# A change to a kernel

A Trainium2 kernel in raw Bass. Each change is traced through the code before it is run; then its result is given, and at the end why.

## The inputs

From the reference program:

~~~python
D_MODEL = 1024
BATCH = 1
SEQ = 256
DEPTH = 2
D_SSM = D_MODEL // 2
SSM_GROUP = 16
SSM_GROUPS = D_SSM // SSM_GROUP
SSM_STATE = 64
DT_MIN = 1e-3
DT_MAX = 1e-1
D_ATTN = D_MODEL - D_SSM
HEAD_DIM = 64
N_HEADS = D_ATTN // HEAD_DIM
MOBA_BLOCK = 256
MOBA_TOPK = 3
Q_CHUNK = 32
REL_BUCKETS = 32
REL_MAX_DIST = 128
CONV_WIDTH = 31
D_CONV = D_MODEL
FFN_HIDDEN = 2816
FFN_CONV_WIDTH = 3
N_EVEN = (DEPTH + 1) // 2
N_ODD = DEPTH // 2
EPS = 1e-6
_first_inputs = first_inputs
_narrow_inputs = first_inputs
GRID_W = 64
CTX_LEN = 256
N_MIXERS = 2
N_MLA = (DEPTH + 1) // 2
N_HYENA = DEPTH // 2
MLA_HEADS = 16
QK_NOPE = 64
QK_ROPE = 32
QK_DIM = QK_NOPE + QK_ROPE
V_HEAD = 64
Q_LORA = 512
KV_LORA = 256
ROPE_THETA = 10000.0
Q_BLOCK = 128
HY_BANDS = 16
HY_POS_DIM = 1 + 2 * HY_BANDS
HY_FILTER_HIDDEN = 64
HY_DECAY_SLOW = math.log(100.0) / 1.5
HY_DECAY_FAST = math.log(100.0) / 0.3
HY_FILTER_INIT = 0.02
D_FF = 2816
F32 = jnp.float32
_drawn_inputs = setup_inputs
def setup_inputs(seed=0):
    out = dict(first_inputs(seed))
    for name, value in second_inputs(seed + 1).items():
        if name != "x":
            out[name + "_2"] = value
    return out
def setup_inputs(seed=0):
    import zlib
    import numpy as np
    out = dict(_drawn_inputs(seed))
    spreads = {}
    factors = {'ctx_2': 8.0,
     'c_ctx_2': 8.0,
     'mod_b_2': 8.0,
     'norm_mix_g_2': 8.0,
     'norm_ffn_g_2': 22.964,
     'mla_w_dq_2': 8.0,
     'mla_g_q_2': 8.0,
     'mla_w_uq_2': 8.0,
     'mla_w_dkv_2': 6.514,
     'mla_g_kv_2': 8.0,
     'mla_w_uk_2': 8.0,
     'mla_w_uv_2': 6.418,
     'mla_w_o_2': 6.906,
     'hy_b_in_2': 8.0,
     'hy_conv_b_2': 8.0,
     'hy_f_b1_2': 4.041,
     'hy_f_freq1_2': 8.0,
     'hy_f_b2_2': 3.249,
     'hy_f_freq2_2': 8.0,
     'hy_decay_2': 4.539,
     'hy_b_out_2': 64.0,
     'ffn_conv_b_2': 61.019}
    for name, (base, spread) in spreads.items():
        noise = np.random.default_rng([zlib.crc32(name.encode()), seed]).standard_normal(out[name].shape)
        drawn = base * np.exp(spread * noise) if base else spread * noise
        out[name] = jnp.asarray(drawn.astype(out[name].dtype))
    for name, factor in factors.items():
        out[name] = (out[name] * factor).astype(out[name].dtype)
    return out
~~~

## The kernel

This version passes the check below. Parts that the changes do not touch are left out, as marked.

~~~python
import math
from contextlib import ExitStack
import numpy as np
import concourse.bass as bass
from concourse import mybir
F32 = mybir.dt.float32
F32R = mybir.dt.float32r
BF16 = mybir.dt.bfloat16
ALU = mybir.AluOpType
ACT = mybir.ActivationFunctionType
AX_X = mybir.AxisListType.X
P = 128
T = 256
D = 1024
DT = D // P
F = 2816
FT = F // P
# ... lines 18 to 20 left out
SSM_G, SSM_H, SSM_P = 32, 16, 64
ST = SSM_G * SSM_P // P
# ... lines 23 to 27 left out
NOPE, ROPE, VH = 64, 32, 64
# ... lines 29 to 51 left out
def consts():
    t = np.arange(T)
    ident = np.eye(P, dtype=np.float32)
    half = ROPE // 2
# ... lines 56 to 98 left out
def weight_chunks(w):
# ... lines 100 to 105 left out
    for name, n in STREAM:
# ... lines 107 to 111 left out
        for c in range(n):
            if name == "glu":
                yield tiled(w["ssm_glu_w"][0])
            elif name == "cm_in":
                yield columns_of(w["cm_w_in"][0], (c % 2) * 4 + c // 2, 256)
            elif name == "dkv":
                yield tiled((dkv[:, :KVL], rotary)[c])
            elif name == "uq":
                yield tiled((uq[:, 8 * c:8 * c + 8, :NOPE] if c < 2 else uq[:, :, NOPE:]).reshape(QL, 512))
            elif name == "ukv":
                yield tiled(w[("mla_w_uk_2", "mla_w_uv_2")[c]][0])
            elif name == "hy_in":
                yield columns_of(w["hy_w_in_2"][0], HY[c], 256)
            else:
                key = {"ab_in": "ab_w_in", "ab_out": "ab_w_out", "cm_out": "cm_w_out", "dq": "mla_w_dq_2", "mla_out": "mla_w_o_2",
                       "hy_out": "hy_w_out_2"}[name]
                yield columns_of(w[key][0], c, 256)
def laid_out(w):
# ... lines 130 to 135 left out
    steps = np.repeat(w["ssm_log_dt"].reshape(ST, 2, 1), SSM_P, 2).reshape(ST, P)
    out["par"] = np.concatenate([steps if n == "log_dt" else w[n].reshape(-1, P) for n, _ in PAR]).T
# ... lines 138 to 155 left out
        self.sem, self.n = sem, 0
# ... lines 157 to 160 left out
def build(nc, A, out):
    with ExitStack() as ctx:
        def sb(name, shape, dt=F32):
            return ctx.enter_context(nc.sbuf_tensor(name, shape, dt))
        names = {}
        def sem(name):
            if name not in names:
                names[name] = ctx.enter_context(nc.semaphore(name))
            return names[name]
        raw = [sb(f"raw{i}", [P, CHUNK]) for i in range(SLOTS)]
# ... lines 171 to 177 stand in the diff
        par = sb("par", [P, PAR_ROWS])
        mod = sb("mod", [P, 5, 48])
        silu_c = sb("silu_c", [P, 24])
        gains = sb("gains", [P, 2, DT])
        std, rstd = sb("std", [P, T]), sb("rstd", [P, T])
        ident = sb("ident_sb", [P, P])
        ones = sb("ones", [P, P])
        zeros = sb("zeros", [P, 512], BF16)
        eps = sb("eps", [P, 1])
        ARENA = 20992
        arena = sb("arena", [P, ARENA])
        def at(off, *shape):
            n = int(np.prod(shape))
            assert off + n <= ARENA, (off, shape)
            v = arena[:, off:off + n]
            if len(shape) == 2:
                v = v.rearrange("p (a b) -> p a b", a=shape[0])
            if len(shape) == 3:
                v = v.rearrange("p (a b c) -> p a b c", a=shape[0], b=shape[1])
            return v
        HALF = DT // 2 * MOD_COLS
        START_SLOTS = 3
        mod_acc = [at(START_SLOTS * HALF + i * 2 * MOD_COLS, 2, MOD_COLS) for i in range(3)]
# ... lines 201 to 206 stand in the diff
        u_t, q_t, k_t = (at(4 * T * i, UT, T) for i in range(3))
        v_tok = at(3 * 4 * T, 2, HEADS * HD)
        PREP = 4 * 4 * T
# ... lines 210 to 221 left out
        padded = at(FREE, DT, T + TAPS - 1)
        sig = at(FREE + DT * (T + TAPS - 1), 2, T)
        mean = at(FREE + DT * (T + TAPS - 1) + 512, T)
# ... lines 225 to 236 left out
        ctx_t = at(FREE + 2048, DT, T)
# ... lines 238 to 253 left out
        hy_cols = sb("hy_cols", [P, 6])
        cols_ = sb("cols", [P, 23, 16])
        small = sb("small", [P, 32])
        g1b = sb("g1b", [P, DT])
        hy_window = hf[:].rearrange("p (a b) c -> p a (b c)", a=2)
        hy_fwd, hy_bwd = at(15360, D), at(16384, D)
        hy_tmp = at(11264 + 2 * T, T)[0:HY_HID, :]
        def mla_s(h, t):
            return hf[:].rearrange("p (a t b) c -> p a t (b c)", a=2, t=2)[:, h % 2, t, :]
        def mla_p(h):
# ... lines 264 to 270 stand in the diff
        Q = {}
        def chunks(name, n):
            Q[name] = sum(k for _, k in stream)
            stream.append((name, n))
        for _name, _count in STREAM:
            chunks(_name, _count)
        LAST_FFN = 3
# ... lines 278 to 280 left out
        hi_done, lo_done, chunk_done = sem("hi_done"), sem("lo_done"), sem("chunk_done")
# ... lines 282 to 285 left out
        for m in range(2 * 4 * MOD_BLOCKS):
# ... lines 287 to 289 left out
            two = late or stage == 3
            buf, landed = ((late_mod_w if late else mla_mod_w, mla_mod_landed) if two else (mod_w, mod_landed))
            key = (two, j % n)
# ... lines 293 to 300 left out
        def ffn_columns(f):
            if f < 2:
                return Q[f"ffn{f}"], [COL["ffn_dw_w"] + (3 * f + t) * FT for t in range(3)], None, COL["ffn_dw_b"] + f * FT, None
            w, b = COL["ffn_conv_w_2"] + (f - 2) * 6 * FT, COL["ffn_conv_b_2"] + (f - 2) * 2 * FT
            return Q[f"ffn{f}"], [w + 2 * t * FT + FT for t in range(3)], [w + 2 * t * FT for t in range(3)], b + FT, b
        def steps_before(f, s):
            return not isinstance(s, int) or f + s > 0
        block = ctx.enter_context(nc.Block())
        def column(name, k=0):
            return lambda t, n=1: par[:, COL[name] + 8 * k + t:COL[name] + 8 * k + t + n]
        def norm_of(src, g, l=None, sh=0, kt=DT, width=D, parts=(h_hi, h_lo)):
            return dict(src=src, kt=kt, width=width, g=g, l=l, sh=sh, parts=parts)
        q_parts = (h_hi[:, 0:QL // P, :], h_lo[:, 0:QL // P, :])
# ... lines 314 to 339 left out
        def _(sp):
            def load(q, i=None):
                s = q % SLOTS
                more = 0 if i is None else 6 * i
                if q >= SLOTS:
                    sp.wait_ge(hi_done, q - SLOTS + 1 + more)
                    sp.wait_ge(lo_done, q - SLOTS + 1 + more)
                src = A["stream"][bass.ds(q + more, 1)].rearrange("o p n -> (o p) n")
                sp.dma_start(raw[s][:], src).then_inc(raw_landed[s], 16)
            def load_mod(m, i=None):
                more = 0 if i is None else 6 * i
                buf, landed, _, n = MOD_HALF[m]
                if m >= n:
                    sp.wait_ge(sem("mod_used"), m - n + 1 + more)
                src = A["mod_stream"][bass.ds(m + more, 1)].rearrange("o p (k n) -> (o p) k n", k=DT // 2)
                sp.dma_start(buf, src).then_inc(landed, 16)
# ... lines 356 to 414 left out
            for name in ("dq", "dkv"):
                load_plain(name)
                if name == "dq":
                    sp.wait_ge(sem("mod_used"), 2 * MB[4])
                    sp.dma_start(ctx_t, A["ctx_t"].rearrange("p (k t) -> p k t", k=DT)).then_inc(sem("ctx_landed"), 16)
                    for n, dst in (("rope_cos", rope_cos), ("rope_sin", rope_sin), ("turn", turn_w)):
                        sp.dma_start(dst, A[n]).then_inc(sem("rope_landed"), 16)
# ... lines 422 to 434 left out
            for n, dst in (("dft", dft), ("idft", idft)):
                sp.dma_start(dst, A[n].rearrange("p (a b t) -> p a b t", a=2, b=2)).then_inc(sem("hy_landed"), 16)
# ... lines 437 to 449 left out
        def _(pool):
# ... lines 451 to 475 left out
            for j in range(ST):
# ... lines 477 to 485 left out
                nc.gpsimd.tensor_tensor(s_[:, 1, :], back_a[:, 1, :], back_b[:, 0, :], ALU.add).then_inc(sem("state_ready"), 1)
# ... lines 487 to 490 left out
        def _(act):
            nxt = [0]
            def hi(q, i=None):
                s = q % SLOTS
                act.wait_ge(raw_landed[s], LANDED[q] + (0 if i is None else 32 * i))
                if q >= SLOTS:
                    act.wait_ge(chunk_done, q - SLOTS + 1 + (0 if i is None else 6 * i))
                nc.scalar.activation(w_hi[s][:], raw[s][:], ACT.Copy).then_inc(hi_done, 1)
# ... lines 499 to 502 left out
            def square(n, p):
                nc.scalar.activation(tiles_of(sq, p), tiles_of(NORMS[n]["src"], p), ACT.Square).then_inc(sem("sq_ready"), 1)
# ... lines 505 to 556 left out
            for c in range(8):
                q = Q["ab_in"] + c
                act.wait_ge(chunk_done, q + 1)
                src = bank[4 + (FILL["ab_in"] + c) % 2][:].rearrange("p (a b) -> p a b", a=2)
                if c < 6:
                    dst = (u_t, q_t, k_t)[c // 2][:, (c % 2) * 2:(c % 2) * 2 + 2, :]
                else:
                    dst = v_tok[:, :, (c - 6) * 256:(c - 5) * 256]
# ... lines 565 to 567 left out
                nc.scalar.activation(dst, src, ACT.Copy).then_inc(bank_free, 1)
                hi_upto(q + 3)
            pT = [hf[:, 4 + 2 * i:6 + 2 * i, :] for i in range(2)]
            for h in range(HEADS):
# ... lines 572 to 578 left out
                nc.scalar.activation(pT[h % 2], bank[6][:].rearrange("p (a b) -> p a b", a=2), ACT.Copy).then_inc(sem("probs_t"), 1)
                act.wait_ge(sem("head_done"), h + 1)
                r = 64 * (h % 2)
                nc.scalar.activation(q_t[r:r + 64, h // 2, :], bank[7][r:r + 64, 0:T], ACT.Copy).then_inc(sem("att_out"), 1)
            act.wait_ge(sem("att_out"), HEADS)
            for p in range(2):
                nc.scalar.activation(tiles_of(h_hi, 2 + p), tiles_of(q_t, p), ACT.Copy).then_inc(sem("part_hi"), 1)
            for n in range(UT):
                act.wait_ge(sem("y_ready"), n + 1)
                nc.scalar.activation(y_ssm[:, n, :], y_ssm[:, n, :], ACT.Gelu_apprx_tanh).then_inc(sem("gelu_done"), 1)
                if n % 2:
                    act.wait_ge(sem("gelu_done"), n + 1)
                    nc.scalar.activation(tiles_of(a_hi, n // 2), tiles_of(y_ssm, n // 2), ACT.Copy).then_inc(sem("part_hi"), 1)
            q = Q["glu"]
            act.wait_ge(chunk_done, q + 1)
            for n in range(UT):
                c0 = COL["ssm_glu_b"] + n
                ins = nc.scalar.activation(u_t[:, n, :], half(4 + n // 2, n % 2), ACT.Sigmoid, bias=par[:, c0:c0 + 1])
                if n % 2:
                    ins.then_inc(bank_free, 1)
            for p in range(2):
                act.wait_ge(sem("ssm_out"), p + 1)
                nc.scalar.activation(tiles_of(h_hi, p), tiles_of(u_t, p), ACT.Copy).then_inc(sem("part_hi"), 1)
            hi_upto(q + 3)
            projection_norm("ab_out", 1)
            def filter_hidden(n):
                act.wait_ge(sem("hy_angle"), n + 1)
                nc.scalar.activation(hid[n], angle[0], ACT.Sin).then_inc(sem("hy_hid"), 1)
            def ffn(f):
                last, two = f == LAST_FFN, f >= 2
                q0, wb, wu, bb, bu_ = ffn_columns(f)
                center = 1 if two else 2
                done = f * (FT // 2)
# ... lines 612 to 630 stand in the diff
                    act.wait_ge(sem("conv_done"), steps + 1)
                    nc.scalar.activation(gate_s, gate_c, ACT.Silu).then_inc(sem("silu_ready"), 1)
                    yield
                    act.wait_ge(sem("act_ready"), steps + 1)
                    nc.scalar.activation(slot_hi(q), act_f, ACT.Copy)\
                        .then_inc(sem("act_hi"), 1)
                    yield
                def slot_hi(q):
                    k = 2 * (((q - q0 + 1) // 3) % 2)
                    return a_hi[:, k:k + 2, :]
                def run(s, q, nq, i=None):
                    g = step(s, q, i)
                    for k in range(3):
                        next(g)
                        if nq + k < NQ or i is not None:
                            hi(nq + k, i)
                g = step(0, q0)
                next(g)
                hi(q0 + 3)
# ... lines 650 to 657 stand in the diff
                    turns = 5
                with act.Fori(0, turns) as i:
                    run(2 * i + 1, q0 + 2, q0 + 5, i)
# ... lines 661 to 667 left out
            for p in range(4):
                q, fill = Q["cm_in"] + 2 * p, FILL["cm_in"] + 2 * p
                hi_upto(q + 3)
                act.wait_ge(chunk_done, q + 2)
                if p:
                    act.wait_ge(bank_free, fill)
                for e in range(2):
                    c0 = COL["cm_b_in"] + DT + 2 * p + e
                    ins = nc.scalar.activation(sig[:, e, :], half(4 + (fill + 1) % 2, e), ACT.Sigmoid, bias=par[:, c0:c0 + 1])
                ins.then_inc(sem("sig_ready"), 1)
                hi_upto(q + 4)
                for e in range(2):
                    for t in range(PE_TAPS):
# ... lines 681 to 683 left out
                        nc.scalar.activation(diag[n], ident[:], ACT.Copy, scale=par[:, c0:c0 + 1]).then_inc(sem("diag_ready"), 1)
# ... lines 685 to 701 left out
            def evacuate(name, n, dst):
                fill = FILL[name] + n
                nc.scalar.activation(dst, bank[4 + fill % 2][:].rearrange("p (a b) -> p a b", a=2), ACT.Copy).then_inc(bank_free, 1)
# ... lines 705 to 709 left out
            for c in range(2):
                act.wait_ge(chunk_done, Q["dq"] + c + 1)
# ... lines 712 to 716 left out
            act.wait_ge(chunk_done, Q["dkv"] + 1)
# ... lines 718 to 721 left out
            act.wait_ge(chunk_done, Q["dkv"] + 2)
# ... lines 723 to 738 left out
            for c in range(3):
                act.wait_ge(chunk_done, Q["uq"] + c + 1)
# ... lines 741 to 751 left out
            def kv_ready(n):
                if n % 8 == 7:
                    act.wait_ge(chunk_done, Q["ukv"] + n // 8 + 1)
# ... lines 755 to 780 left out
            def mla_result(h):
                act.wait_ge(sem("mla_head"), h + 1)
                r = 64 * (h % 2)
                nc.scalar.activation(q_head[r:r + 64, h - h % 2, :], bank[7][r:r + 64, 0:T], ACT.Copy).then_inc(sem("mla_out"), 1)
                if h % 4 == 3:
                    act.wait_ge(sem("mla_out"), h + 1)
                    nc.scalar.activation(tiles_of(h_hi, h // 4), attended(h // 4), ACT.Copy).then_inc(sem("part_hi"), 1)
            mla_exp(0)
            for h in range(MH):
                for t in range(2):
                    k = 8 * (h % 2) + 4 * t
                    act.wait_ge(sem("mla_recip"), 2 * h + t + 1)
                    ins = nc.scalar.activation(mla_s(h, t), mla_s(h, t), ACT.Copy, scale=small[:, k + 3:k + 4])
# ... lines 794 to 799 left out
                for e in range(2):
                    ins = nc.scalar.activation(mla_p(h)[:, 2 * e:2 * e + 2, :], bank[4 + e][:].rearrange("p (a b) -> p a b", a=2), ACT.Copy)
                ins.then_inc(sem("mla_probs_t"), 1)
                if h:
                    mla_result(h - 1)
            mla_result(MH - 1)
            projection_norm("mla_out", 11)
# ... lines 807 to 812 stand in the diff
                if j >= 2:
                    act.wait_ge(sem("hy_conv"), j - 1)
                for e in range(2):
                    c0 = COL["hy_b_in_2"] + 2 * c + e
                    ins = nc.scalar.activation(z_b[j % 2][:, e, :], half(4 + fill % 2, e), ACT.Identity, bias=par[:, c0:c0 + 1])
# ... lines 818 to 826 left out
                if j in HY_FILTER:
                    n = HY_FILTER.index(j)
                    act.wait_ge(sem("filter_done"), n + 1)
                    for part, dst in enumerate((f_re, f_im)):
                        for ft in range(2):
                            ins = nc.scalar.activation(dst[:, ft, 512 * n:512 * n + 512], bank[2 * part + ft][:], ACT.Copy)
                    ins.then_inc(sem("filter_ready"), 1)
                if j in HY_TURN:
                    n = HY_TURN.index(j)
                    act.wait_ge(sem("v_turned"), n + 1)
                    nc.scalar.activation(hy_v[:, :, 256 * n:256 * n + 256], bank[6 + n % 2][:].rearrange("p (a b) -> p a b", a=2), ACT.Copy)\
                        .then_inc(sem("hy_v_ready"), 1)
            for p in range(4):
                act.wait_ge(sem("hy_y_ready"), p + 1)
                nc.scalar.activation(tiles_of(h_hi, p), z_c[:, DT + 2 * p:DT + 2 * p + 2, :], ACT.Copy).then_inc(sem("part_hi"), 1)
# ... lines 842 to 845 left out
        def _(dve):
# ... lines 847 to 850 left out
            def lo(q, i=None):
                s = q % SLOTS
                dve.wait_ge(hi_done, q + 1 + (0 if i is None else 6 * i))
# ... lines 854 to 861 left out
            def mod_block(b, c0, i=None, merge=False):
                per = 0 if i is None else i
# ... lines 864 to 888 left out
                if merge:
                    chain_wait(last[1])
                    nc.vector.tensor_tensor(acc[:, 0, :], acc[:, 0, :], acc[:, 1, :], ALU.add).then_inc(sem("mod_used"), 1)
            more = [0]
            def chain_wait(n):
                dve.wait_ge(chain.sem, n + more[0])
# ... lines 895 to 902 left out
            def reduce_angle(dst, src, tmp):
                two_pi = 2 * np.pi
                hi_ = 6.28125
# ... lines 906 to 975 left out
                        ins = nc.vector.scalar_tensor_tensor(hf[:, k, :], v["src"][:, k, :], gain(k), rstd[:], ALU.mult, ALU.mult)
# ... lines 977 to 1021 left out
            def y_out(n):
                c0 = COL["ssm_d"] + n
                dve.wait_ge(sem("ssm_y_done"), 4 * n + 4)
                nc.vector.scalar_tensor_tensor(y_ssm[:, n, :], u_t[:, n, :], par[:, c0:c0 + 1], bank[4 + n % 2][:, 0:T],
                                               ALU.mult, ALU.add).then_inc(sem("y_ready"), 1)
            def head(h):
# ... lines 1028 to 1034 left out
                nc.vector.scalar_tensor_tensor(s, bank[3][:].rearrange("p (a b) -> p a b", a=2), HD ** -0.5,
                                               sq[:, 2 * (h % 4):2 * (h % 4) + 2, :], ALU.mult, ALU.add).then_inc(sem("scores_used"), 1)
# ... lines 1037 to 1049 left out
            def part_lower(n, dst, src, up):
                dve.wait_ge(sem("part_hi"), n)
                nc.vector.tensor_tensor(dst, src, up.bitcast(F32), ALU.subtract).then_inc(sem("part_ready"), 1)
            for p, n in enumerate(PART["attention"]):
                part_lower(n, tiles_of(h_lo, 2 + p), tiles_of(q_t, p), tiles_of(h_hi, 2 + p))
# ... lines 1055 to 1059 left out
            for p, n in enumerate(PART["ssm"]):
                part_lower(n, tiles_of(h_lo, p), tiles_of(u_t, p), tiles_of(h_hi, p))
            lo_upto(Q["glu"] + 3)
            def add_to_x(name, l, g):
                for c in range(4):
                    dve.wait_ge(chunk_done, Q[name] + c + 1)
                    for e in range(2):
                        k = 2 * c + e
                        ins = nc.vector.scalar_tensor_tensor(x[:, k, :], half(4 + (FILL[name] + c) % 2, e), mod[:, l, g + k:g + k + 1],
                                                             x[:, k, :], ALU.mult, ALU.add)
# ... lines 1070 to 1075 left out
            def filter_angle(n):
                dve.wait_ge(sem("hy_mlp"), n + 1)
                if n:
                    dve.wait_ge(sem("hy_hid"), 1)
                link(nc.vector.tensor_scalar(angle[1], bank[6][0:HY_HID, 0:T], hy_cols[0:HY_HID, 2 * n:2 * n + 1],
                                             hy_cols[0:HY_HID, 2 * n + 1:2 * n + 2], ALU.add, ALU.mult))
                reduce_angle(angle[0], angle[1], hy_tmp).then_inc(sem("hy_angle"), 1)
            def ffn(f, l, b0, c0):
                last, two = f == LAST_FFN, f >= 2
                q0, wb, wu, _, _ = ffn_columns(f)
                done = f * (FT // 2)
                def taps(dst, b, w, s):
                    n = [None, None]
                    shifts = ((0, 1), (2, -1)) if two else ((1, 1), (0, 2))
                    for k, (tap, d) in enumerate(shifts):
# ... lines 1091 to 1097 stand in the diff
                    return ins
# ... lines 1099 to 1115 stand in the diff
                    yield
                    dve.wait_ge(sem("act_hi"), steps + 1)
                    k = 2 * (((q - q0 + 1) // 3) % 2)
                    nc.vector.tensor_tensor(a_lo[:, k:k + 2, :], act_f, a_hi[:, k:k + 2, :].bitcast(F32), ALU.subtract)\
                        .then_inc(sem("act_lo"), 1)
                    yield
                def run(s, q, nq, i, blocks):
# ... lines 1123 to 1128 stand in the diff
                            mod_block(b0 + blocks[k], c0, i, merge=True)
                g = step(0, q0)
                next(g)
                lo(q0 + 3)
# ... lines 1133 to 1140 stand in the diff
                with dve.Fori(0, turns) as i:
                    more[0] = per_turn * i
                    run(2 * i + 1, q0 + 2, q0 + 5, i, {0: 0, 2: 1})
                    run(2 * i + 2, q0 + 5, q0 + 8, i, {0: 2})
                assert chain.n - start == per_turn, (chain.n - start, per_turn)
                chain.n = start + turns * per_turn
                more[0] = 0
# ... lines 1148 to 1151 left out
                if b0 is not None:
                    mod_block(b0 + 15, c0, merge=True)
                for k in range(DT):
                    if k < DT - 2:
                        dve.wait_ge(sem("down_done"), 3 * f + k // 2 + 1)
                    else:
                        dve.wait_ge(chunk_done, q0 + 33)
                    ins = nc.vector.scalar_tensor_tensor(x[:, k, :], half(k // 2, k % 2), mod[:, l, 40 + k:41 + k], x[:, k, :],
                                                         ALU.mult, ALU.add)
                    if k % 2:
                        ins.then_inc(sem("x_ready"), 1)
                if b0 is not None:
# ... lines 1164 to 1169 left out
            def bias_to_x(name, l):
                link(nc.vector.tensor_tensor(g1b[:], mod[:, l, 16:24], columns(name), ALU.mult))
                for k in range(DT):
                    ins = nc.vector.tensor_scalar(x[:, k, :], x[:, k, :], g1b[:, k:k + 1], None, ALU.add)
# ... lines 1174 to 1183 left out
            def add_taps(p):
                dve.wait_ge(sem("diag_used"), 2 * PE_TAPS * (p + 1))
                h_ = hf[:, 2 * p:2 * p + 2, :]
                nc.vector.tensor_tensor(h_, h_, bank[p % 3][:].rearrange("p (a b) -> p a b", a=2), ALU.add).then_inc(sem("conv_out"), 1)
            for p in range(4):
# ... lines 1189 to 1191 left out
                for e in range(2):
                    k = 2 * p + e
                    c0 = COL["cm_b_in"] + k
                    ins = nc.vector.scalar_tensor_tensor(padded[:, k, TAPS - 1:], half(4 + fill % 2, e), par[:, c0:c0 + 1], sig[:, e, :],
                                                         ALU.add, ALU.mult)
# ... lines 1197 to 1231 left out
            for p in range(4):
                dve.wait_ge(sem("ln_silu"), p + 1)
                link(nc.vector.tensor_copy(tiles_of(h_hi, p), tiles_of(hf, p)))
                nc.vector.tensor_tensor(tiles_of(h_lo, p), tiles_of(hf, p), tiles_of(h_hi, p).bitcast(F32), ALU.subtract).then_inc(sem("h_ready"), 1)
            dve.wait_ge(sem("ctx_mod_done"), CTX_BLOCKS)
            link(nc.vector.tensor_tensor(mod[:, 2, 0:16], bank[3][:, 0:16], par[:, COL["mod_b_2"]:COL["mod_b_2"] + 16], ALU.add))
# ... lines 1238 to 1255 left out
            nc.vector.tensor_tensor(k_pe[:, 1, :], k_pe[:, 1, :], q_p[:, 0, :], ALU.add).then_inc(sem("k_pe_ready"), 1)
# ... lines 1257 to 1268 left out
            nc.vector.tensor_tensor(q_p, q_p, q_raw, ALU.add).then_inc(sem("q_pe_ready"), 1)
# ... lines 1270 to 1277 left out
            def mla_lower(p):
                part_lower(PART["mla_out"][p], tiles_of(h_lo, p), attended(p), tiles_of(h_hi, p))
# ... lines 1280 to 1291 left out
            mod_out(4, MB[4] + MOD_BLOCKS, "mod_b_2", 48)
            add_to_x("mla_out", 3, 16)
            norm(11)
            lo_upto(Q["mla_out"] + 6)
# ... lines 1296 to 1301 stand in the diff
                dve.wait_ge(sem("filter_ready"), 2)
                part = slice(512 * n, 512 * n + 512)
                for ft in range(2):
                    fr, fi = f_re[:, ft, part], f_im[:, ft, part]
# ... lines 1306 to 1314 left out
                    ins = nc.vector.tensor_tensor(y_im[:, ft, part], p2, p3, ALU.add)
# ... lines 1316 to 1319 left out
            for j, c in enumerate(HY):
# ... lines 1321 to 1327 left out
                for tap, d in ((1, 0), (0, 1), (2, -1)):
                    for e in range(2):
                        k = 2 * c + e
                        w = par[:, cw + 24 * tap + k:cw + 24 * tap + k + 1]
                        if tap == 1:
                            ins = nc.vector.tensor_scalar(z_c[:, k, :], zb[:, e, :], w, par[:, cb + k:cb + k + 1], ALU.mult, ALU.add)
                        else:
                            chain_wait(n[e])
                            o, i_ = (z_c[:, k, 1:], zb[:, e, 0:T - 1]) if d > 0 else (z_c[:, k, 0:T - 1], zb[:, e, 1:])
                            ins = nc.vector.scalar_tensor_tensor(o, i_, w, o, ALU.mult, ALU.add)
# ... lines 1338 to 1344 left out
                if j in HY_TAPS:
# ... lines 1346 to 1355 left out
                    nc.vector.tensor_tensor(hy_s[:, t, :], hy_fwd, hy_bwd, ALU.add)
# ... lines 1357 to 1382 left out
        def _(pe):
# ... lines 1384 to 1395 left out
            def mod_turn(b, column, i=None, parts=2):
                ring = sums_of(b)
                pe.wait_ge(sem("mod_used"), 2 * b + 2 + (0 if i is None else 6 * i))
# ... lines 1399 to 1423 left out
            def chunk_ready(q, i=None):
                pe.wait_ge(lo_done, q + 1 + (0 if i is None else 6 * i))
            def w_at(q, k, kt, c0, n=P):
                s, w = q % SLOTS, CHUNK // kt
                return w_hi[s][:, k * w + c0:k * w + c0 + n], w_lo[s][:, k * w + c0:k * w + c0 + n]
            def feature_chunk(q, fill, kt, hh, hl, staged=None, order=None):
# ... lines 1430 to 1432 left out
                for n in range(tiles):
# ... lines 1434 to 1436 left out
                    for j, k in enumerate(order):
                        if staged is not None and n == 0 and j % 2 == 0:
                            pe.wait_ge(staged[0], staged[1][j // 2])
                        ins = three(half(bb, n % 2), w_at(q, k, kt, n * P), (hh[:, k, :], hl[:, k, :]), j == 0, j == kt - 1)
                ins.then_inc(chunk_done, 1)
# ... lines 1442 to 1452 left out
            for c in range(6, 8):
# ... lines 1454 to 1461 left out
                ins.then_inc(chunk_done, 1)
                late_turn(c - 1)
            late_turn(7)
            def bu(j):
# ... lines 1466 to 1468 left out
                for e in range(2):
                    ins = nc.tensor.matmul(half(j % 3, e), b_turned[r, e, j // 4, :], u_t[r, j // 4, :], start=True, stop=True)
# ... lines 1471 to 1480 left out
            def scores(h):
# ... lines 1482 to 1484 left out
                for t in range(2):
                    ins = nc.tensor.matmul(half(3, t), q_t[r, h // 2, t * P:(t + 1) * P], k_t[r, h // 2, :], start=True, stop=True)
# ... lines 1487 to 1519 left out
            def filter_layer(n):
                if n:
                    pe.wait_ge(sem("hy_hid"), 1)
                else:
                    pe.wait_ge(sem("hy_net_landed"), 16 * 7)
                nc.tensor.matmul(bank[6][0:HY_HID, 0:T], hy_w[n], (pos, hid[0])[n], start=True, stop=True).then_inc(sem("hy_mlp"), 1)
            def ffn(f, b0):
                q0 = Q[f"ffn{f}"]
# ... lines 1528 to 1534 stand in the diff
                        if j == 0:
                            pe.wait_ge(sem("conv_done"), done + s) if steps_before(f, s) else None
                        else:
                            pe.wait_ge(sem("act_ready"), done + s) if steps_before(f, s) else None
                        for n in range(2):
                            for k in range(DT):
                                if staged is not None and j + n == 0 and k % 2 == 0:
                                    pe.wait_ge(staged[0], staged[1][k // 2])
                                ins = three(half(4 + j, n), w_at(q + j, k, DT, n * P), (h_hi[:, k, :], h_lo[:, k, :]), k == 0, k == DT - 1)
                        ins.then_inc(chunk_done, 1)
                def down(s, q, i=None, last=False):
                    chunk_ready(q, i)
# ... lines 1547 to 1551 left out
                    for k, n in order:
                        ins = three(half(n // 2, n % 2), w_at(q, k, 2, n * P), (a_hi[:, k0 + k, :], a_lo[:, k0 + k, :]),
                                    False, last and k == 1, skip_group_check=True)
                        if last and k == 1 and n % 2 and n < DT - 1:
# ... lines 1556 to 1563 stand in the diff
                        up_gate(s, q, i)
                        if b0 is not None and e:
                            mod_turn(b0 + 1, 9 * i + 3, i, parts=1)
                        down(s - 1, q + 2, i)
                        if b0 is not None:
                            mod_turn(b0 + 2 * e, 9 * i + 6 * e, i, parts=1)
                down(10, q0 + 32, last=True)
                if b0 is not None:
# ... lines 1572 to 1581 left out
            def conv_taps(p):
# ... lines 1583 to 1585 left out
                for e in range(2):
                    for t in range(PE_TAPS):
                        n, t0 = e * PE_TAPS + t, TAPS - PE_TAPS + t
                        pe.wait_ge(sem("diag_ready"), 2 * PE_TAPS * p + n + 1)
                        nc.tensor.matmul(half(p % 3, e), diag[n], padded[:, 2 * p + e, t0:t0 + T], start=(t == 0),
# ... lines 1591 to 1599 left out
            for p in range(4):
                for c in range(2 * p, 2 * p + 2):
                    feature_chunk(Q["cm_in"] + c, FILL["cm_in"] + c, DT, h_hi, h_lo, staged=None if c else h_of(2))
# ... lines 1603 to 1619 left out
            for c in range(2):
                feature_chunk(Q["dq"] + c, FILL["dq"] + c, DT, h_hi, h_lo, staged=None if c else h_of(6))
# ... lines 1622 to 1624 left out
            for c in range(2):
# ... lines 1626 to 1633 left out
                ins.then_inc(chunk_done, 1)
# ... lines 1635 to 1645 left out
            for b in range(2):
                for e in range(2):
                    ins = nc.tensor.matmul(half(b, e), turn_w, q_raw[:, 2 * b + e, :], start=True, stop=True)
                ins.then_inc(sem("q_turned"), 1)
            pe.wait_ge(sem("h_ready"), H[11])
            for c in range(2):
                q = Q["ukv"] + c
                chunk_ready(q)
                for n in range(8):
                    fill = FILL["ukv"] + 8 * c + n
                    pe.wait_ge(bank_free, fill - 1)
                    for k in range(KVL // P):
                        hh, hl = (kv_part(v)[:, k].rearrange("p a b -> p (a b)") for v in (a_hi, a_lo))
                        if c == 0:
                            ins = three(bank[4 + fill % 2][:], w_at(q, k, KVL // P, n * P), (hh, hl), k == 0, k == 1)
                        else:
                            tok = slice((n // 2) * P, (n // 2 + 1) * P)
                            ins = three(bank[4 + fill % 2][:], w_at(q, k, KVL // P, (n % 2) * 512, 512), (hh[:, tok], hl[:, tok]),
                                        k == 0, k == 1, swap=True)
                    ins.then_inc(chunk_done if n == 7 else sem("kv_filled"), 1)
# ... lines 1666 to 1698 left out
                if h:
                    mla_values(h - 1)
            mla_values(MH - 1)
# ... lines 1702 to 1707 stand in the diff
                if j in HY_TAPS:
                    t = HY_TAPS.index(j)
                    pe.wait_ge(sem("hy_hid"), 2)
# ... lines 1711 to 1741 left out
            for c in range(4):
# ... lines 1743 to 1745 left out
                for e in range(2):
                    k = 2 * c + e
                    for part, y in enumerate((y_re, y_im)):
                        for ft in range(2):
                            ins = nc.tensor.matmul(half(4 + fill % 2, e), y[:, ft, k * P:(k + 1) * P], idft[:, part, ft, :],
# ... lines 1751 to 1755 left out
def kernel(**inputs):
# ... lines 1757 to 1761 left out
    for name, a in list(laid_out(w).items()) + list(consts().items()):
        a = np.ascontiguousarray(a)
        arrays["in_" + name] = a
        A[name] = nc.dram_tensor("in_" + name, a.shape, mybir.dt.from_np(a.dtype), kind="ExternalInput").ap()
# ... lines 1766 to 1769 left out
~~~

## The check

Each version is built for the chip and then run in the instruction-level simulator with its race detector on. The run must end, and the outputs must be finite and agree with the reference within bounds. A version can fail by a data race, a semaphore race, a deadlock, NaN or inf, wrong values, a read of memory that it has not written, or a refusal by the build. The simulator fills memory that was never written with NaN and refuses most reads of bytes that still belong to an earlier tile.

## Change 1, to the kernel above

~~~diff
--- before.py
+++ after.py
@@ -171,7 +171,8 @@
         w_hi = [sb(f"w_hi{i}", [P, CHUNK], F32R) for i in range(SLOTS)]
         w_lo = [sb(f"w_lo{i}", [P, CHUNK], F32R) for i in range(SLOTS)]
         x = sb("x", [P, DT, T])
-        h_hi, h_lo = sb("h_hi", [P, DT, T], F32R), sb("h_lo", [P, DT, T], F32R)
+        h_both = sb("h_both", [P, 2, DT, T], F32R)
+        h_hi, h_lo = h_both[:, 0], h_both[:, 1]
         a_hi, a_lo = sb("a_hi", [P, DT, T], F32R), sb("a_lo", [P, DT, T], F32R)
         hf = sb("hf", [P, DT, T])
         sq = sb("sq", [P, DT, T])
@@ -201,6 +202,7 @@
         ffn0 = START_SLOTS * HALF + 3 * 2 * MOD_COLS
         gate_c, up_c, gate_s, act_f = (at(ffn0 + 512 * i, 2, T) for i in range(4))
         FREE = ffn0 + 4 * 512
+        gate_z, up_z = (at(FREE + 512 * i, 2, T) for i in range(2))
         mod_w = [at((0 if i < START_SLOTS else FREE - START_SLOTS * HALF) + i * HALF, DT // 2, MOD_COLS) for i in range(MOD_SLOTS)]
         e_re, e_im = at(FREE, ST, T), at(FREE + ST * T, ST, T)
         TAIL = FREE + 2 * ST * T
@@ -264,7 +266,8 @@
             return sq[:, 4 * (h % 2):4 * (h % 2) + 4, :]
         def kv_part(v):
             return v[:, 0:4, :].rearrange("p (a b) c -> p a b c", a=2)
-        bank = [ctx.enter_context(nc.psum_tensor(f"bank{i}", [P, 512], F32)) for i in range(8)]
+        banks = ctx.enter_context(nc.psum_tensor("banks", [P, 8, 512], F32))
+        bank = [banks[:, i] for i in range(8)]
         def half(b, e):
             return bank[b][:, e * T:(e + 1) * T]
         stream = []
@@ -612,19 +615,22 @@
                 def step(s, q, i=None):
                     more = 0 if i is None else 6 * i
                     steps = done + s
-                    act.wait_ge(chunk_done, q + 1 + more)
+                    if two:
+                        act.wait_ge(sem("gate_sum"), (f - 2) * (FT // 2) + s + 1)
+                    else:
+                        act.wait_ge(chunk_done, q + 1 + more)
                     for e in range(2):
-                        ins = nc.scalar.activation(gate_c[:, e, :], half(4, e), ACT.Identity,
+                        ins = nc.scalar.activation(gate_c[:, e, :], gate_z[:, e, :] if two else half(4, e), ACT.Identity,
                                                    scale=par[:, bass.ds(wb[center] + 2 * s + e, 1)],
                                                    bias=par[:, bass.ds(bb + 2 * s + e, 1)])
                     ins.then_inc(sem("tap_ready"), 1)
                     yield
                     if two:
-                        act.wait_ge(chunk_done, q + 2 + more)
+                        act.wait_ge(sem("up_sum"), (f - 2) * (FT // 2) + s + 1)
                         if steps_before(f, s):
                             act.wait_ge(sem("act_ready"), steps)
                         for e in range(2):
-                            ins = nc.scalar.activation(up_c[:, e, :], half(5, e), ACT.Identity,
+                            ins = nc.scalar.activation(up_c[:, e, :], up_z[:, e, :], ACT.Identity,
                                                        scale=par[:, bass.ds(wu[center] + 2 * s + e, 1)],
                                                        bias=par[:, bass.ds(bu_ + 2 * s + e, 1)])
                         ins.then_inc(sem("up_tap_ready"), 1)
@@ -650,8 +656,6 @@
                 next(g)
                 hi(q0 + 4)
                 next(g)
-                if f == 2:
-                    filter_hidden(1)
                 if last:
                     turns = 4
                 else:
@@ -807,6 +811,7 @@
             filter_hidden(0)
             ffn(2)
             norm_x(12, 12)
+            filter_hidden(1)
             for j, c in enumerate(HY):
                 q, fill = Q["hy_in"] + j, FILL["hy_in"] + j
                 act.wait_ge(chunk_done, q + 1)
@@ -1091,7 +1096,8 @@
                         for e in range(2):
                             if k:
                                 chain_wait(n[e])
-                            o, src = (dst[:, e, d:], half(b, e)[:, 0:T - d]) if d > 0 else (dst[:, e, 0:T - 1], half(b, e)[:, 1:T])
+                            v = b[:, e, :] if two else half(b, e)
+                            o, src = (dst[:, e, d:], v[:, 0:T - d]) if d > 0 else (dst[:, e, 0:T - 1], v[:, 1:T])
                             ins = nc.vector.scalar_tensor_tensor(o, src, par[:, bass.ds(w[tap] + 2 * s + e, 1)], o, ALU.mult, ALU.add)
                             if not k:
                                 n[e] = chain.on(ins)
@@ -1099,17 +1105,26 @@
                 def step(s, q, i=None):
                     more_q = 0 if i is None else 6 * i
                     steps = done + s
+                    if two:
+                        dve.wait_ge(chunk_done, q + 1 + more_q)
+                        dve.wait_ge(sem("conv_done"), steps)
+                        nc.vector.tensor_tensor(gate_z, banks[:, 4:6, 0:T], banks[:, 4:6, T:2 * T], ALU.add).then_inc(sem("gate_sum"), 1)
+                        yield
                     dve.wait_ge(sem("tap_ready"), steps + 1)
-                    taps(gate_c, 4, wb, s).then_inc(sem("conv_done"), 1)
+                    taps(gate_c, gate_z if two else 4, wb, s).then_inc(sem("conv_done"), 1)
+                    if two:
+                        dve.wait_ge(chunk_done, q + 2 + more_q)
+                        nc.vector.tensor_tensor(up_z, banks[:, 6:8, 0:T], banks[:, 6:8, T:2 * T], ALU.add).then_inc(sem("up_sum"), 1)
                     yield
                     value = bank[5][:].rearrange("p (a b) -> p a b", a=2)
                     if two:
                         dve.wait_ge(sem("up_tap_ready"), (f - 2) * (FT // 2) + s + 1)
-                        taps(up_c, 5, wu, s).then_inc(sem("up_done"), 1)
+                        taps(up_c, up_z, wu, s).then_inc(sem("up_done"), 1)
                         value = up_c
                         dve.wait_ge(sem("up_done"), (f - 2) * (FT // 2) + s + 1)
                     dve.wait_ge(sem("silu_ready"), steps + 1)
-                    dve.wait_ge(chunk_done, q + 2 + more_q)
+                    if not two:
+                        dve.wait_ge(chunk_done, q + 2 + more_q)
                     if steps_before(f, s):
                         dve.wait_ge(sem("act_hi"), steps)
                     nc.vector.tensor_tensor(act_f, value, gate_s, ALU.mult).then_inc(sem("act_ready"), 1)
@@ -1123,6 +1138,8 @@
                     g = step(s, q, i)
                     for k in range(3):
                         next(g)
+                        if two and k == 2:
+                            next(g)
                         if nq + k < NQ or i is not None:
                             lo(nq + k, i)
                         if b0 is not None and k in blocks:
@@ -1133,8 +1150,8 @@
                 next(g)
                 lo(q0 + 4)
                 next(g)
-                if f == 2:
-                    filter_angle(1)
+                if two:
+                    next(g)
                 turns = 4 if last else 5
                 start = chain.n
                 per_turn = (8 if two else 4) + (3 * 7 if b0 is not None else 0)
@@ -1296,6 +1313,7 @@
             filter_angle(0)
             ffn(2, 3, None, None)
             norm(12)
+            filter_angle(1)
             cw, cb = COL["hy_conv_w_2"], COL["hy_conv_b_2"]
             def product(n):
                 dve.wait_ge(sem("spectrum"), n + 1)
@@ -1528,7 +1546,25 @@
                 done = f * (FT // 2)
                 for b in range(4):
                     nc.tensor.matmul(bank[b][:], zeros[:, 0:P], zeros[:], start=True, stop=False, skip_group_check=True)
+                def wide(s, q, i=None, staged=None):
+                    for j in range(2):
+                        chunk_ready(q + j, i)
+                        if steps_before(f, s):
+                            pe.wait_ge(sem(("gate_sum", "up_sum")[j]), (f - 2) * (FT // 2) + s)
+                        for n in range(2):
+                            b = bank[4 + 2 * j + n]
+                            for k in range(DT):
+                                if staged is not None and j + n == 0 and k % 2 == 0:
+                                    pe.wait_ge(staged[0], staged[1][k // 2])
+                                hi_, lo_ = w_at(q + j, k, DT, n * P)
+                                nc.tensor.matmul(b.rearrange("p (a b) -> p a b", a=2), hi_, h_both[:, :, k, :], start=k == 0, stop=False,
+                                                 skip_group_check=True)
+                                ins = nc.tensor.matmul(b[:, T:2 * T], lo_, h_hi[:, k, :], start=False, stop=k == DT - 1,
+                                                       skip_group_check=True)
+                        ins.then_inc(chunk_done, 1)
                 def up_gate(s, q, i=None, staged=None):
+                    if f >= 2:
+                        return wide(s, q, i, staged)
                     more = 0 if i is None else 6 * i
                     for j in range(2):
                         chunk_ready(q + j, i)
@@ -1556,8 +1592,6 @@
                             ins.then_inc(sem("down_done"), 1)
                     ins.then_inc(chunk_done, 1)
                 up_gate(0, q0, staged=h_of(FFN_NORM[f]))
-                if f == 2:
-                    filter_layer(1)
                 with pe.Fori(0, 5) as i:
                     for e in range(2):
                         s, q = 2 * i + 1 + e, q0 + 2 + 3 * e
@@ -1702,6 +1736,7 @@
             projection("mla_out", 11, part_of("mla_out"))
             filter_layer(0)
             ffn(2, None)
+            filter_layer(1)
             norm_sum(12)
             for j in range(len(HY)):
                 feature_chunk(Q["hy_in"] + j, FILL["hy_in"] + j, DT, h_hi, h_lo, staged=None if j else h_of(12))
~~~

### Trace

1. The diff, hunk by hunk.
 - `h_hi`, `h_lo` become views of one F32R tensor `h_both` [P, 2, 8, 256].
 - `gate_z`, `up_z` are arena views [P, 2, 256] at `FREE` and `FREE + 512`.
 - Eight PSUM tensors become one `banks` [P, 8, 512]; `bank[i]` is a view.
 - ACT `step`: for f >= 2 it waits on `gate_sum`/`up_sum` and reads `gate_z`/`up_z`.
 - ACT, DVE and PE: the second filter layer moves from inside `ffn(2)` to after it.
 - DVE `taps`: SBUF source for f >= 2.
 - DVE `step`: two new adds, PSUM plus PSUM, and one more yield.
 - DVE `run` and prologue: one more `next(g)`.
 - PE: `wide` writes banks 4, 5 for the gate and 6, 7 for the up half, 512 columns each.

2. Space and views. `h_both` holds the same bytes as the two tensors it replaces, and `banks` the same 16 KiB per partition. The new z buffers lie in the existing arena, so SBUF does not grow. Bank i starts at 2048·i bytes, so each matmul output [P, 2, 256] fp32 is exactly one bank.

3. Is the wide arithmetic right? At k = 0, `start=k == 0` clears the bank and writes hi·h_hi in 0:256 and hi·h_lo in 256:512. The second matmul adds lo·h_hi into `b[:, T:2 * T]` with `start=False`; those columns have their bits set, so it adds. Only one group is open per bank, hence no other group is cleared. The sum of the halves is the three-term product. The moving operand is 2 × 256 = 512 columns, which is legal.

4. Generator counts. For f >= 2 the DVE step now yields after `gate_sum`, after `up_sum`, after `act_ready` and after `act_lo`: four. The prologue makes four calls with `lo(q0 + 3)` and `lo(q0 + 4)` between them. `run` makes one call for k = 0, one for k = 1 and two for k = 2, again four. The chain increments still come from `taps`, 2 + 2 per step, so 8 per two-step turn matches `per_turn`.

5. Does the new order deadlock? At s = 0, PE emits q0 and q0 + 1 with waits `gate_sum >= 0` and `up_sum >= 0`. DVE adds the gate half, ACT taps, DVE convolves and adds the up half, ACT computes up tap and SiLU, DVE gives `act_ready`, ACT `act_hi`, DVE `act_lo`. At s = 1, PE needs `gate_sum >= 1`, `up_sum >= 1` and the lo parts of q0 + 2, q0 + 3, all issued before. `down(0)` then takes q0 + 4 and the lo part issued after the second `next`. A middle trip, s = 5, has the same form with waits of 5; s = 10 waits for 10. No cycle appears in the printed lines.

6. Reuse of z buffers. `gate_sum` for step s overwrites `gate_z`. DVE first executes `dve.wait_ge(sem("conv_done"), steps)`, which covers the previous taps, and those had waited for ACT's `tap_ready`. For `up_z`, the previous step waited on `up_tap_ready` and `up_done`. Reads by DVE of its own sum follow an ACT increment that itself waited on the sum. These closures hold. Other tenants of the arena at `FREE` during `ffn(2)` are partly left out.

7. Operands of the added Vector instruction: `tensor_tensor(gate_z, banks[:, 4:6, 0:T], banks[:, 4:6, T:2 * T], ALU.add)`. Both tensor inputs are PSUM. The Trainium skill's PSUM page says that a VectorE instruction may take at most one tensor input from PSUM, and that trn2 reads a second as zeros without an error. On silicon the sum would lose hi·h_lo + lo·h_hi, leaving a lower-precision product. Whether the builder refuses this or the simulator models the zeros is not shown. It is a genuine rule violation, with H or F as possible forms.

8. Who last used banks 6 and 7 before the first wide step of `ffn(2)`? PE runs `filter_layer(0)`, which writes `bank[6][0:HY_HID, 0:T]` and increments `hy_mlp`, then enters `ffn(2)`. DVE runs `norm(11)`, `lo_upto(Q["mla_out"] + 6)`, then `filter_angle(0)`, whose `tensor_scalar` reads `bank[6][0:HY_HID, 0:T]`, and only then `ffn(2, ...)`.

9. Does anything make PE's write to bank 6 wait for that read? In `wide` with s = 0, j = 1, n = 0 the bank is 4 + 2 = 6. The waits met are:
 - `chunk_ready(q0 + 1)`. The four `mla_out` chunks precede q0, and `ffn` itself starts with `lo(q0 + 3)`, so `lo_upto` converted q0 to q0 + 2 before `filter_angle(0)`.
 - `up_sum >= (2 - 2)·11 + 0 = 0`, always true.
 - the staged waits at j = 0 on `h_of(FFN_NORM[2])`, the norm following `mla_out`, which is norm 11; its increments are before `filter_angle(0)` in DVE's program.
 No printed wait is on `hy_angle`, `hy_hid` or anything after the read. The read and the `start=True` write share bank 6 and its partitions.

10. What ordered this before? The old `up_gate` used banks 4 and 5 only. Bank 6 was next written by `filter_layer(1)`, which has `pe.wait_ge(sem("hy_hid"), 1)`, and ACT gives that after `hy_angle`, hence after the DVE read. The hunk moves that call past `ffn(2)`, so its wait no longer stands before bank 6's next writer. By time the DVE read may well come first, since PE has 32 matmuls of j = 0 to run, but no semaphore makes it so.

11. Remaining places. `filter_layer(1)` after `ffn(2)` writes bank 6 after `down(10)`; that needs the last activation parts, which follow the last `up_sum`, so this reuse is ordered. Its `hy_hid >= 1` is long met. For `ffn(3)`, the wait is `up_sum >= 11`, and norm increments follow the Hyena work, so banks 6 and 7 are separated there. Which bank `norm_sum(12)` uses is left out, so its relation to `filter_angle(1)`'s later read stays open.

12. Weighing. The bank-6 pair in step 9 is unordered on every schedule, and a race detector that follows semaphores should report it early in `ffn(2)`. The two-PSUM add is the rival: a build refusal would come earlier, silent zeros later. With no shown sign that the build refuses it, the expected first failure is the race between DVE's `filter_angle(0)` read and PE's first wide up chunk.

Verdict before the run: it fails with a data race (chance of passing: 22 in 100).

### Result

The version was refused by the build.

~~~text
AssertionError: tensor_tensor: in0 and in1 cannot both be in PSUM; an instruction reads at most one non-scalar input from PSUM (copy one to SBUF first)
  line 850, in build: @block.vector
  line 1314, in _: ffn(2, 3, None, None)
  line 1148, in ffn: next(g)
  line 1111, in step: nc.vector.tensor_tensor(gate_z, banks[:, 4:6, 0:T], banks[:, 4:6, T:2 * T], ALU.add).then_inc(sem("gate_sum"), 1)
~~~

## Trying a fix

Step 7 found this. Line 1111, reached through `next(g)` in `ffn(2, 3, None, None)`, passes `banks[:, 4:6, 0:T]` and `banks[:, 4:6, T:2 * T]` as in0 and in1; the `up_z` add repeats the slip. The unordered bank-6 reuse of steps 9 and 10 is mended too.

~~~diff
--- before.py
+++ after.py
@@ -1109,5 +1109,6 @@
                         dve.wait_ge(chunk_done, q + 1 + more_q)
                         dve.wait_ge(sem("conv_done"), steps)
-                        nc.vector.tensor_tensor(gate_z, banks[:, 4:6, 0:T], banks[:, 4:6, T:2 * T], ALU.add).then_inc(sem("gate_sum"), 1)
+                        chain_wait(chain.on(nc.vector.tensor_copy(gate_z, banks[:, 4:6, 0:T])))
+                        nc.vector.tensor_tensor(gate_z, gate_z, banks[:, 4:6, T:2 * T], ALU.add).then_inc(sem("gate_sum"), 1)
                         yield
                     dve.wait_ge(sem("tap_ready"), steps + 1)
@@ -1115,5 +1116,6 @@
                     if two:
                         dve.wait_ge(chunk_done, q + 2 + more_q)
-                        nc.vector.tensor_tensor(up_z, banks[:, 6:8, 0:T], banks[:, 6:8, T:2 * T], ALU.add).then_inc(sem("up_sum"), 1)
+                        chain_wait(chain.on(nc.vector.tensor_copy(up_z, banks[:, 6:8, 0:T])))
+                        nc.vector.tensor_tensor(up_z, up_z, banks[:, 6:8, T:2 * T], ALU.add).then_inc(sem("up_sum"), 1)
                     yield
                     value = bank[5][:].rearrange("p (a b) -> p a b", a=2)
@@ -1155,5 +1157,5 @@
                 turns = 4 if last else 5
                 start = chain.n
-                per_turn = (8 if two else 4) + (3 * 7 if b0 is not None else 0)
+                per_turn = (12 if two else 4) + (3 * 7 if b0 is not None else 0)
                 with dve.Fori(0, turns) as i:
                     more[0] = per_turn * i
@@ -1736,4 +1738,5 @@
             projection("mla_out", 11, part_of("mla_out"))
             filter_layer(0)
+            pe.wait_ge(sem("hy_angle"), 1)
             ffn(2, None)
             filter_layer(1)
~~~

Each add now has one PSUM input and one SBUF input, and the chain wait orders the copy before it. Two more chain counts per step make 12 per turn. PE waits for `hy_angle` before `ffn(2)`, so bank 6 is read first; the DVE work behind that count needs no chunk of `ffn(2)`. PE was not yet built, and left-out tenants of the arena at `FREE` could still overlap `gate_z` or `up_z`. Passing is somewhat likelier than not. Chance of passing: 62 in 100.

The patched version passed the check.

The run confirms the patch as a whole; no run tested the `hy_angle` wait alone, and the patched version was not run on a chip. The fault is cured. The forecast's "needs no chunk of `ffn(2)`" is wrong: `lo_upto` likely waits for weight chunks up to `q0 + 2`; what it needs none of is `chunk_done` from `ffn(2)`. The wait before `ffn(2)` also holds the first gate matmuls, which write only banks 4 and 5, until `filter_angle(0)` has ended.

## Why change 1 failed

The rule that decides the case is the limit of one PSUM tensor input per VectorE instruction, given on the Trainium skill's PSUM page; the build enforces it when the instruction is created. Before the change each tap in DVE's `taps` was a `scalar_tensor_tensor` with `half(b, e)` as its one PSUM tensor and `o` in SBUF.

On a chip. The build refuses this version, so no program exists and nothing reaches a chip.

On a chip. The build refuses this version, so no program exists and nothing reaches a chip.

The trace in hindsight. Step 7 had the instruction and the rule but left open who enforces it. The error is in step 12: "With no shown sign that the build refuses it" ranked the bank-6 race first. The check lists a refusal by the build among the ways to fail, and the breach could be read off the printed operands.

The race in steps 9 and 10 is an argument from the code that no run tested alone. In the failing version the wait at `f` = 2, `s` = 0 is `up_sum` >= 0, which orders nothing against the read of bank 6 by `filter_angle(0)`. In the patched version `pe.wait_ge(sem("hy_angle"), 1)` stands before `ffn(2, None)`, and that count follows the read. Only the first write to bank 6 needs this wait, so a place inside `wide` at j = 1 would do too.

Step 9 inferred what `lo_upto` converts, since its body is left out. The inference is likely right: `filter_angle(0)` comes directly after that call, and `ffn` starts with `lo(q0 + 3)`.

To carry over. When a change adds a VectorE instruction, or moves an operand of one to PSUM, check the memory of each tensor input first; pointer scalars do not count. Two tensor inputs of a `tensor_tensor` in PSUM are an operand fault that the build refuses, and it ranks ahead of any race found in the same version.
